# A change to a kernel

A Trainium2 kernel in Tile. Each change is traced through the code before it is run; then its result is given, and at the end why.

## The inputs

From the reference program:

~~~python
D_MODEL = 1024
BATCH = 1
SEQ = 256
DEPTH = 1
GRID_W = 64
CTX_LEN = 256
N_HEADS = 6
QK_NOPE_DIM = 128
QK_ROPE_DIM = 64
V_HEAD_DIM = 128
Q_LORA_RANK = 384
KV_LORA_RANK = 256
MLA_WIDTH = N_HEADS * V_HEAD_DIM
FOURIER_GROUPS = 4
FOURIER_GROUP_DIM = 64
FOURIER_WIDTH = FOURIER_GROUPS * FOURIER_GROUP_DIM
MIX_WIDTH = MLA_WIDTH + FOURIER_WIDTH
IN_PROJ_WIDTH = FOURIER_WIDTH + Q_LORA_RANK + KV_LORA_RANK + QK_ROPE_DIM
ROPE_BASE = 10000.0
Q_BLOCK = 128
N_EXPERTS = 32
TOP_K = 4
D_FF = 1024
SWIGLU_LIMIT = 7.0
SWIGLU_ALPHA = 1.702
EXPERT_BLOCK = 128
RMS_EPS = 1e-6
N_MOD = 6
D_A = D_MODEL // 2
GMLP_GROUPS = 4
GMLP_CHUNK = 128
D_B = D_MODEL // 2
CONV_WIDTH = 31
HEAD_DIM = 64
N_HEADS_2 = D_MODEL // 128
D_C = N_HEADS_2 * HEAD_DIM
MOBA_BLOCK = 256
MOBA_TOPK = 3
Q_CHUNK = 128
N_BRANCH = 3
D_BRANCH = 512
W_IN_COLS = 3 * D_A + 3 * D_B + 4 * D_C + N_BRANCH * D_MODEL
ALPHA = (2 * DEPTH) ** 0.25
BETA = (8 * DEPTH) ** -0.25
LN_EPS = 1e-5
DEPTH_3 = 2
N_MOD_3 = 9
def setup_inputs(seed=0):
    out = dict(first_inputs(seed))
    for name, value in second_inputs(seed + 1).items():
        if name != "x":
            out[name + "_2"] = value
    for name, value in third_inputs(seed + 2).items():
        if name != "x":
            out[name + "_3"] = value
    return out
def setup_inputs(seed=0):
    import zlib
    import numpy as np
    out = dict(_drawn_inputs(seed))
    spreads = {}
    factors = {'norm_ffn_post': 2.742,
     'norm_q_lat': 6.343,
     'b_gate': 8.0,
     'b_up': 8.0,
     'b_down': 8.0,
     'mod_b_3': 5.453,
     'norm_g_3': 3.539,
     'pool_scale_3': 6.277,
     'diff_lambda_3': 8.0,
     'diff_subln_g_3': 7.573}
    for name, (base, spread) in spreads.items():
        noise = np.random.default_rng([zlib.crc32(name.encode()), seed]).standard_normal(out[name].shape)
        drawn = base * np.exp(spread * noise) if base else spread * noise
        out[name] = jnp.asarray(drawn.astype(out[name].dtype))
    for name, factor in factors.items():
        out[name] = (out[name] * factor).astype(out[name].dtype)
    return out
~~~

## The kernel

This version passes the check below. Parts that the changes do not touch are left out, as marked.

~~~python
import math
from contextlib import ExitStack, contextmanager
import numpy as np
import concourse.bass as bass
import concourse.tile as tile
from concourse import mybir
F32 = mybir.dt.float32
F32R = mybir.dt.float32r
I32 = mybir.dt.int32
U32 = mybir.dt.uint32
AF = mybir.ActivationFunctionType
OP = mybir.AluOpType
# ... lines 13 to 15 left out
T = 256
D = 1024
KD = 8
# ... lines 19 to 45 left out
def shape_constants():
# ... lines 47 to 50 left out
    out["sel"] = (p[:, None] % 64 - 32 * (p[None, :] // 64)).astype(f)
# ... lines 52 to 54 left out
    out["iota64"] = np.tile(np.arange(64, dtype=f), (128, 2))
# ... lines 56 to 98 left out
    for g, win in enumerate((2, 4, 8, 16)):
        lo = np.clip(t - win // 2, 0, T)
        hi = np.clip(t + win // 2, 0, T)
        inside = (t[:, None] >= lo[None, :]) & (t[:, None] < hi[None, :])
        band[g] = inside / (hi - lo).astype(f)[None, :] - np.eye(T, dtype=f)
# ... lines 104 to 107 left out
CON_M = ("ident", "sel", "strict", "iota32", "iota64")
# ... lines 109 to 118 left out
def emit(ctx, tc, A, out, dumps=None, upto=99):
    nc = tc.nc
    pe, act, dve, pool, sp = nc.tensor, nc.scalar, nc.vector, nc.gpsimd, nc.sync
    persist = ctx.enter_context(tc.tile_pool(name="persist", bufs=1))
    def pool_of(stack, name):
        return stack.enter_context(tc.tile_pool(name=name, bufs=1, reuse_waits="tile"))
# ... lines 125 to 130 left out
    def mm_tile(name="mm"):
        return bank("mm", name)
    def ac_tile(name="ac"):
        return bank("ac", name)
# ... lines 135 to 139 left out
    vec = persist.tile([128, NVEC], F32, name="vec")
# ... lines 141 to 145 left out
    x = persist.tile([128, KD, T], F32, name="x")
    ones = persist.tile([128, 128], F32, name="ones")
    dve.memset(ones, 1.0)
    unit = persist.tile([128, 32], F32, name="unit")
    dve.memset(unit, 0.0)
    dve.memset(unit[:, 0:1], 1.0)
    eps6 = persist.tile([128, 1], F32, name="eps6")
    dve.memset(eps6, 1e-6)
    eps5 = persist.tile([128, 1], F32, name="eps5")
    dve.memset(eps5, 1e-5)
    ident = persist.tile([128, 128], F32, name="ident")
    sp.dma_start(ident, A["con_m"][:, 0:128])
    con = {}
    def router_constants():
        for n in ("sel", "strict", "iota32", "iota64"):
            o, k = OFF_M[n]
            con[n] = persist.tile([128, k], F32, name="c_" + n)
            sp.dma_start(con[n], A["con_m"][:, o:o + k])
        o, k = ROW["b_router"]
        con["b_r"] = persist.tile([128, k], F32, name="b_r")
        sp.dma_start(con["b_r"], A["rows"][0:1, o:o + k].broadcast_to([128, k]))
    mod1 = persist.tile([128, 2, 48], F32, name="mod1")
    mod3 = persist.tile([128, 2, 72], F32, name="mod3")
    der = persist.tile([128, 192], F32, name="der")
    derp = [0]
    cst3 = persist.tile([128, KD, 32], F32, name="cst3")
# ... lines 172 to 177 left out
    def token_sums(ps, k, last, ap, n):
        for i in range(n // 128):
            pe.matmul(ps[:, i:i + 1], ap[:, i * 128:(i + 1) * 128], ones[:, 0:1], start=k == 0 and i == 0,
                      stop=last, skip_group_check=True)
    def token_rows(ps, small, n):
        for i in range(n // 128):
            pe.transpose(ps[:, i * 128:(i + 1) * 128], small[:, i:i + 1].to_broadcast([128, 128]), ident)
        return ps[:, :n]
    def rms_rstd(tp, xs, dim, n, eps=eps6, sqtag=None, tile=None, keep=None):
        ps = (tile or mm_tile)("nps")
        for k, ap in enumerate(xs):
            if n == T:
                sq = persist.tile([128, n], F32, name="sq", bufs=2)
# ... lines 191 to 194 left out
        sm = persist.tile([128, 8], F32, name="nsm", bufs=4)
# ... lines 196 to 199 left out
        return token_rows(ps, sm[:, 4:8], n)
    def hl_tiles(dims):
        return [persist.tile([128] + dims, F32R, name=n, tag=n) for n in ("hi", "lo")]
    def preload(f):
        t = persist.tile([128, 1], F32, name="pre", bufs=2)
        tc.keep_in_program_order(act.activation(t, eps6, f))
    def transpose(dst, src):
        pe.transpose(dst, src, ident)
    ringA = persist_ring = ctx.enter_context(tc.tile_pool(name="ringA", bufs=1))
# ... lines 209 to 215 left out
        p, tag, bufs = ring["pat"][ring["n"] % len(ring["pat"])]
# ... lines 217 to 227 left out
    def split(dst_hi, dst_lo, src):
        act.activation(dst_hi, src, AF.Copy)
        dve.tensor_tensor(dst_lo, src, dst_hi.bitcast(F32), op=OP.subtract)
# ... lines 231 to 237 left out
    class ModVec:
# ... lines 239 to 270 left out
        def finish(self):
            rows = 32 * self.ng
            sb = persist.tile([128, 512], F32, name="modsb", tag="modsb")
            act.activation(sb[:rows], self.ps[:rows], AF.Copy)
            pt = self.bank("modpt")
            for b in range(4):
                pe.transpose(pt[:, b * rows:(b + 1) * rows], sb[:rows, b * 128:(b + 1) * 128], ident[:rows, :rows])
            v = pt[:, :4 * rows].rearrange("p (b j i) -> p j b i", b=4, i=32)
# ... lines 279 to 281 left out
    def phase1():
        with ExitStack() as st:
            p1 = pool_of(st, "p1")
            ssx = persist.tile([128, 2], F32, name="ssx")
# ... lines 286 to 293 left out
            def mod(r):
                return ModVec(persist, A["w_mod"], 2048 * r, 4, cst, V("b_mod", 16 * r, 16),
# ... lines 296 to 299 left out
            rs = [rms_rstd(p1, [src[:, k, :] for k in range(KD)], D, T, tile=ac_tile, keep=keep)
# ... lines 301 to 320 left out
            kvps = [ac_tile("kv0"), ac_tile("kv1")]
            krps, ups = ac_tile("krp"), mm_tile("up")
            qps = [mm_tile("q0"), mm_tile("q1")]
            for c in range(4):
                for kk in range(2):
                    w = wsplit(win[c][:, kk:kk + 1, :], 1024)
                    for t in w:
                        act.activation(t[:, :, 960:], t[:, :, 896:960].bitcast(F32), AF.Copy)
                    k = 2 * c + kk
                    for s, src in ((1, xc), (0, x)):
                        t = p1.tile([128, T], F32, name="ht", bufs=2)
                        dve.scalar_tensor_tensor(t, src[:, k, :], G1[:, s, k:k + 1], rs[s], op0=OP.mult, op1=OP.mult)
                        hi = hh[0][:, k, s, :]
                        act.activation(hi, t, AF.Identity, bias=mod1[:, s, k:k + 1])
                        dve.scalar_tensor_tensor(hh[1][:, k, s, :], t, mod1[:, s, k:k + 1], hi.bitcast(F32),
                                                 op0=OP.add, op1=OP.subtract)
# ... lines 337 to 347 left out
                    for i in range(2):
                        ht = [t[:, 128 * i:128 * i + 128] for t in hx]
                        mm3(ups[:, i * T:(i + 1) * T], ht, wc(0, 256), f and i == 0, l, skip_group_check=True)
# ... lines 351 to 356 left out
            for i in range(2):
                act.activation(kvl[:, i, :], kvps[i], AF.Copy)
# ... lines 359 to 361 left out
            act.activation(u, v3(ups), AF.Copy)
# ... lines 363 to 372 left out
            def rotate(dst, src_sb):
                ps = mm_tile()
                pe.matmul(ps[:, :T], CA("rope_r"), src_sb, start=True, stop=True)
                t2 = p1.tile([128, T], F32, name="rot", tag="ht", bufs=2)
# ... lines 377 to 389 left out
            for h in range(6):
                ps = ac_tile("kn")
# ... lines 392 to 394 left out
                act.activation(kn[:, h, :], ps, AF.Copy)
            for i in range(4):
                for g in range(2):
                    ps = ac_tile("v")
# ... lines 399 to 403 left out
                    if g:
                        act.activation(vv[:, i, g * 384:(g + 1) * 384], ps[:, :384], AF.Copy)
                    else:
                        dve.tensor_copy(vv[:, i, g * 384:(g + 1) * 384], ps[:, :384])
            for j in range(3):
                w = wsplit(wqr[j], 384)
                ps = mm_tile("qn")
# ... lines 411 to 414 left out
                act.activation(qn[:, 2 * j:2 * j + 2, :], v3(ps), AF.Copy, scale=sc)
                wr = [p1.tile([128, 3, 128], F32R, name=n, tag=n) for n in ("wrhi", "wrlo")]
                for t, d in zip(w, wr):
                    for i in range(2):
                        act.activation(d[:, :, 64 * i:64 * i + 64], t[:, :, 192 * i + 128:192 * i + 192].bitcast(F32),
                                       AF.Copy)
                ps = mm_tile("qr")
# ... lines 422 to 424 left out
                act.activation(qr, ps[:, :T], AF.Copy, scale=sc)
# ... lines 426 to 432 left out
            wor = [load(kcols(A["w_out"], 256 * i, 256), 8, 256) for i in range(4)]
            mix = hl_tiles([KD, T])
            def four():
                ab = p1.tile([128, 2, 2, T], F32, name="ab", tag="kvl")
                for f in range(2):
                    ps = ac_tile("f1")
# ... lines 439 to 443 left out
                    act.activation(ab[:, f].rearrange("p v t -> p (v t)"), ps, AF.Copy)
                    ps = ac_tile("f2")
                    pe.matmul(ps[:, :T], CA("dft_cc"), ab[:, f, 0, :], start=True, stop=False)
                    pe.matmul(ps[:, :T], CA("dft_ss"), ab[:, f, 1, :], start=False, stop=True)
                    fr = p1.tile([128, T], F32, name="fr", tag="ht", bufs=2)
                    act.activation(fr, ps[:, :T], AF.Copy)
                    ps = ac_tile("f3")
                    pe.matmul(ps[:, :T], wf[:, f, :], fr, start=True, stop=True)
                    split(mix[0][:, 6 + f, :], mix[1][:, 6 + f, :], ps[:, :T])
            def scores(h):
                b = 64 * (h % 2)
                out = []
                for i in range(2):
                    ps = mm_tile("S")
                    pe.matmul(ps, qn[:, h, i * 128:(i + 1) * 128], kn[:, h, :], start=True, stop=False)
                    pe.matmul(ps, qrr[b:b + 64, h // 2, i * 128:(i + 1) * 128],
                              kro[b:b + 64].rearrange("p s t -> p (s t)"), start=False, stop=True)
                    out.append(ps)
                return out
            S = scores(0)
            for h in range(6):
                PT = p1.tile([128, 4, T], F32, name="PT", bufs=2)
                cur, S = S, scores(h + 1) if h < 5 else None
                for i in range(2):
                    ps = cur[i]
                    sm = p1.tile([128, 4], F32, name="sm", bufs=4)
                    dve.tensor_reduce(sm[:, 0:1], ps, axis=AX.X, op=OP.max, negate=True)
                    P = p1.tile([128, 512], F32, name="P", bufs=3)
                    act.activation(P, ps, AF.Exp, bias=sm[:, 0:1], accum_out=sm[:, 2:3])
                    dve.reciprocal(sm[:, 3:4], sm[:, 2:3])
                    dve.tensor_scalar(P, P, sm[:, 3:4], None, op0=OP.mult)
                    pt = ac_tile("pt")
                    for k in range(4):
                        transpose(pt[:, k * 128:(k + 1) * 128], P[:, k * 128:(k + 1) * 128])
                    act.activation(PT[:, :, i * 128:(i + 1) * 128], pt.rearrange("p (k q) -> p k q", k=4), AF.Copy)
                ps = ac_tile("av")
                for k in range(4):
                    pe.matmul(ps[:, :T], vv[:, k, h * 128:(h + 1) * 128], PT[:, k, :], start=k == 0, stop=k == 3)
                split(mix[0][:, h, :], mix[1][:, h, :], ps[:, :T])
                if h == 0:
                    four()
            gp = vtile(8)
            dve.tensor_tensor(gp, mod1[:, 0, 16:24], V("norm_attn_post"), op=OP.mult)
            wst = persist.tile([128, KD, 3], F32, name="wst1")
            dve.memset(wst[:, :, 0], 1.0)
            dve.tensor_tensor(wst[:, :, 1], gp, gp, op=OP.mult)
            dve.tensor_copy(wst[:, :, 2], gp)
            router_constants()
            sps = ac_tile("wos")
            v = sps[:, 0:8].rearrange("p (i c) -> p i c", i=2)
            xy = p1.tile([128, KD, T], F32, name="xy", tag="bigc")
            wo, sqs = [], []
            def stats(j):
                for k in (2 * j, 2 * j + 1):
                    for i in range(2):
                        c = slice(i * 128, i * 128 + 128)
                        pe.matmul(v[:, i, 0:2], sqs[j][:, T * (k % 2):T * (k % 2) + T][:, c], wst[:, k, 0:2],
                                  start=k == 0 and i == 0, stop=k == KD - 1, skip_group_check=True)
                        pe.matmul(v[:, i, 2:3], xy[:, k, c], wst[:, k, 2:3], start=False, stop=k == KD - 1,
                                  skip_group_check=True)
            ws = []
            def wo_split(k):
                if k < KD:
                    c = 128 * (k % 2)
                    ws.append(wsplit(wor[k // 2][:, :, c:c + 128], 128))
            wo_split(0)
            wo_split(1)
            preload(AF.Sqrt)
            for j in range(4):
                ps = mm_tile("wo")
                for jj in range(2):
                    k0 = 2 * j + jj
                    o = ps[:, jj * T:(jj + 1) * T]
                    w = ws.pop(0)
                    with ExitStack() as order:
                        if k0:
                            order.enter_context(tc.issue_after(last.ins))
# ... lines 521 to 528 stand in the diff
                sqs.append(sq)
                wo.append(ps)
# ... lines 531 to 538 stand in the diff
            dve.tensor_tensor(cc, cc, r, op=OP.mult)
# ... lines 540 to 550 stand in the diff
    wtiles = {}
    nload = [0]
    def load_upto(n):
        while nload[0] < min(n, 12 * NE):
            e, j = divmod(nload[0], 12)
            W = ("w_gate", "w_up", "w_down")[j // 4]
            wtiles.setdefault(e, [[], [], []])[j // 4].append(load(krows(A[W][e], 2 * (j % 4), 2), 2, 1024))
            nload[0] += 1
    def moe(wo, gp, rr):
        with ExitStack() as st:
            ringB = pool_of(st, "ringB")
            ring["pat"] += [(ringB, "rawb", RB)] * RB
            p = pool_of(st, "pm")
            braw = p.tile([128, 3, 512], F32, name="braw", tag="xg")
            sp.dma_start(braw, A["bexp"].rearrange("p (m n) -> p m n", n=512))
            load_upto(NSLOT)
            G = vtile(8)
            dve.scalar_tensor_tensor(G, mod1[:, 0, 32:40], 1.0, V("norm_ffn_pre"), op0=OP.add, op1=OP.mult)
            hhi, hlo = hl_tiles([2, D])
            h = p.tile([128, KD, T], F32, name="h2", tag="yx")
            lps = ac_tile("lg")
            wr = V("w_router").rearrange("p (k e) -> p k e", e=NE)
            for k in range(KD):
# ... lines 574 to 588 stand in the diff
            zero = p.tile([128, 512], F32R, name="zero", tag="g")
            pool.memset(zero.bitcast(F32), 0.0)
            m8 = p.tile([128, 2, 8], F32, name="m8")
            i8 = p.tile([128, 2, 8], U32, name="i8")
            f8 = p.tile([128, 2, 8], F32, name="f8")
            rk = p.tile([128, 2, 32], F32, name="rk")
            wt = p.tile([128, 2, 32], F32, name="wt")
            sl = p.tile([128, 2, 32], F32, name="sl")
            oh = p.tile([128, 2, 4, 32], F32, name="oh", tag="Sw")
            ex = p.tile([128, 2, 4], F32, name="ex")
            es = p.tile([128, 2, 2], F32, name="es")
            for i in range(2):
                dve.max(m8[:, i, :], lg[:, i, :])
                dve.max_index(i8[:, i, :], m8[:, i, :], lg[:, i, :])
            dve.tensor_copy(f8, i8)
            for i in range(2):
# ... lines 605 to 611 stand in the diff
            pe.matmul(rps[:, 64:96], ones, sl[:, 0, :], start=True, stop=False)
            pe.matmul(rps[:, 64:96], ones, sl[:, 1, :], start=False, stop=True)
            dve.scalar_tensor_tensor(rk, rps[:, 0:64].rearrange("p (i e) -> p i e", i=2), 1.0, sl,
                                     op0=OP.add, op1=OP.mult)
# ... lines 616 to 629 stand in the diff
                dve.tensor_reduce(es[:, :, 0], ex, axis=AX.X, op=OP.add)
                dve.reciprocal(es[:, :, 1], es[:, :, 0])
                dve.tensor_tensor(ex, ex, es[:, :, 1:2].to_broadcast([128, 2, 4]), op=OP.mult)
# ... lines 633 to 644 stand in the diff
            def select(e, s0, sdst, pdst, q=""):
                for i in range(2):
                    if s0:
                        rs = p.tile([128, 1], F32, name="rs", tag="rs" + q, bufs=2)
                        dve.tensor_scalar(rs, rk[:, i, e:e + 1], float(-s0), None, op0=OP.add)
                    else:
                        rs = rk[:, i, e:e + 1]
                    if sdst is not None:
                        dve.tensor_scalar(sdst[:, i, :], con["iota64"][:, :64], rs, None, op0=OP.is_equal)
                    if pdst is not None:
                        n = pdst.shape[2]
                        dve.tensor_scalar(pdst[:, i, :], con["iota64"][:, :n], rs, wt[:, i, e:e + 1],
                                          op0=OP.is_equal, op1=OP.mult)
            def gather(sel, n, xg):
                m = 512 // n
                for d0 in range(0, KD, m):
                    ps = mm_tile("xg")
                    for d in range(m):
                        j = 0
                        for i in range(2):
                            for part in (hhi, hlo):
                                pe.matmul(ps[:, d * n:(d + 1) * n], part[:, i, (d0 + d) * 128:(d0 + d + 1) * 128],
                                          sel[:, i, :], start=j == 0, stop=j == 3)
                                j += 1
                    v = ps.rearrange("p (d s) -> p d s", s=n)
                    if d0 // m % 2:
                        act.activation(xg[:, d0:d0 + m, :], v, AF.Copy)
                    else:
                        dve.tensor_copy(xg[:, d0:d0 + m, :], v)
            def weighted(pw, pet):
                ps = mm_tile("pwt")
                for i in range(2):
                    transpose(ps[:, i * 128:(i + 1) * 128], pw[:, i, :])
                act.activation(pet, ps[:, :T], AF.Copy)
            def bias_mm(ps, bs, m):
                pe.matmul(ps, bs, bhl[:, m, :], start=True, stop=False, skip_group_check=True)
            def ffn(e, xg, bs, ahead):
                ps = []
                for m in range(2):
                    t = mm_tile("gu")
                    bias_mm(t, bs, m)
                    for k in range(KD):
                        for hh in range(2):
                            pe.matmul(t[64 * hh:64 * hh + 64, :], xg[:, k, :],
                                      wtiles[e][m][k // 2][:, k % 2, 512 * hh:512 * hh + 512],
                                      start=False, stop=k == KD - 1, skip_group_check=True)
                        if ahead and k % 2:
                            load_upto(12 * e + 4 * m + k // 2 + 1 + NSLOT)
                    ps.append(t)
                return ps
            def swiglu(ps):
                g = p.tile([128, 512], F32, name="g")
                dve.tensor_scalar(g, ps[0], 7.0, None, op0=OP.min)
                s = p.tile([128, 512], F32, name="sg")
                act.activation(s, g, AF.Sigmoid, scale=1.702)
                dve.tensor_tensor(s, s, g, op=OP.mult)
                u = p.tile([128, 512], F32, name="uu")
                dve.tensor_scalar(u, ps[1], 7.0, -7.0, op0=OP.min, op1=OP.max)
                dve.scalar_tensor_tensor(u, u, 1.0, s, op0=OP.add, op1=OP.mult)
                return u
            def down(e, u, bs, ahead):
                pt = mm_tile("at")
                for b in range(4):
                    transpose(pt[:, b * 128:(b + 1) * 128], u[:, b * 128:(b + 1) * 128])
                at = p.tile([128, 4, 128], F32, name="at")
                act.activation(at, pt.rearrange("p (b s) -> p b s", b=4), AF.Copy)
                y = mm_tile("y")
                bias_mm(y, bs, 2)
                for k in range(KD):
                    for hd in range(2):
                        pe.matmul(y[64 * hd:64 * hd + 64, :], at[:, k % 4, (k // 4) * 64:(k // 4) * 64 + 64],
                                  wtiles[e][2][k // 2][:, k % 2, 512 * hd:512 * hd + 512],
                                  start=False, stop=k == KD - 1, skip_group_check=True)
                    if ahead and k % 2:
                        load_upto(12 * e + 8 + k // 2 + 1 + NSLOT)
                return y
            def combine(ys, pet, r0, r1):
                for dt in range(KD):
                    pe.matmul(acc[dt // 2][:, (dt % 2) * T:(dt % 2) * T + T], ys[r0:r1, dt * 128:(dt + 1) * 128],
                              pet[r0:r1, :], start=False, stop=False, skip_group_check=True)
            def bias_sel(e, q=""):
                bs = p.tile([128, 128], F32R, name="bs", tag="bs" + q, bufs=1 if q else 2)
                dve.tensor_scalar(bs, con["sel"], float(e), None, op0=OP.is_equal)
                return bs
            def evac_y(y, ys, r0):
                act.activation(ys[r0:r0 + 64, 0:512], y[0:64, :], AF.Copy)
                dve.tensor_copy(ys[r0:r0 + 64, 512:], y[64:128, :])
            def overflow(e, cv, blk):
                with tc.If(cv > CAP * blk, preferred_fallthrough_block=False):
                    sel = p.tile([128, 2, 64], F32R, name="So", tag="S")
                    pw = p.tile([128, 2, 128], F32, name="Swo", tag="Sw")
                    dve.memset(pw, 0.0)
                    select(e, CAP * blk, sel, pw[:, :, :64], "o")
                    ov = p.tile([128, 2048], F32, name="ov", tag="yx")
                    xg = ov[:, D:D + 512].rearrange("p (k s) -> p k s", k=KD)
                    gather(sel, 64, xg)
                    pet = ov[:, D + 512:D + 512 + T]
                    weighted(pw, pet)
                    bs = bias_sel(e, "o")
                    y = down(e, swiglu(ffn(e, xg, bs, False)), bs, False)
                    ys = ov[:, 0:D]
                    evac_y(y, ys, 0)
                    combine(ys, pet, 0, 64)
                    if blk < 3:
# ... lines 749 to 756 stand in the diff
            def weighted_pair(e):
                pw = p.tile([128, 2, 128], F32, name="Sw", tag="Sw")
                for j in range(2):
                    select(e + j, 0, None, pw[:, :, 64 * j:64 * j + 64])
                pet = p.tile([128, T], F32, name="pet", tag="pet", bufs=2)
# ... lines 762 to 769 stand in the diff
                overflow(e, cv, 1)
                bs = bias_sel(e)
                j = 64 * (e % 4)
                ps = ffn(e, xg[:, :, j:j + 64], bs, True)
                u = swiglu(ps)
                if pend:
                    combine(*pend)
# ... lines 777 to 784 stand in the diff
                evac_y(y, ys, 64 * (e % 2))
                if e % 2:
                    pend = (ys, pet, 0, 128)
            combine(*pend)
            yx = p.tile([128, KD, T], F32, name="yx", tag="yx")
            gp = vtile(8)
            dve.tensor_tensor(gp, mod1[:, 0, 40:48], V("norm_ffn_post"), op=OP.mult)
            preload(AF.Sqrt)
            ya = [acc[k // 2][:, (k % 2) * T:(k % 2) * T + T] for k in range(KD)]
            r = rms_rstd(p, ya, D, T)
            rs = p.tile([128, T], F32, name="rs", tag="g")
            act.activation(rs, r, AF.Copy)
            xhl = hl_tiles([KD, T])
            for k in range(KD):
                dve.scalar_tensor_tensor(yx[:, k, :], ya[k], gp[:, k:k + 1], rs, op0=OP.mult, op1=OP.mult)
                dve.tensor_tensor(x[:, k, :], x[:, k, :], yx[:, k, :], op=OP.add)
                split(xhl[0][:, k, :], xhl[1][:, k, :], x[:, k, :])
            dump("x2", x)
            return xhl
    class Halves(list):
        def __init__(self, n):
            self.n = n
        def __getitem__(self, i):
            q, k, c = i
            if isinstance(k, slice):
                o = k.start // self.n
                return list.__getitem__(self, o)[q, k.start - o * self.n:k.stop - o * self.n, c]
            return list.__getitem__(self, k // self.n)[q, k % self.n, c]
    class Weights:
        def __init__(self, p, specs):
            self.p, self.specs = p, specs
            self.ready = {}
        def ahead(self, i, n):
            for j in range(i, min(i + n, len(self.specs))):
                self.ready[j] = self.get(j)
        def get(self, i):
            if i in self.ready:
                return self.ready.pop(i)
            ap, k, c = self.specs[i]
            t = load(ap, k, c)
            h = k // 2
            hi, lo = Halves(h), Halves(h)
            for a, b in ((0, h), (h, k)):
                whi, wlo = [self.p.tile([128, 1024], F32R, name=n, tag=n, bufs=m)[:, :h * c].rearrange(
                    "p (k n) -> p k n", n=c) for n, m in (("whi", NHI), ("wlo", NLO))]
                act.activation(whi, t[:, a:b, :], AF.Copy)
                dve.tensor_tensor(wlo, t[:, a:b, :], whi.bitcast(F32), op=OP.subtract)
                hi.append(whi)
                lo.append(wlo)
            return hi, lo
    mods_done = set()
    def mod3_steps(p, groups, dv):
        for i, r in groups:
            ng = 4 if r < 4 else 2
            m = ModVec(p, A["mod_w_3"][i], 2048 * r, ng, cst3, V("mod_b_3", 72 * i + 16 * r, 4 * ng),
                       lambda _: mod3[:, i, 16 * r:16 * r + 4 * ng], 1, md_tile, dv)
            for k in range(KD):
                m.step()
                if k == KD - 1:
                    mods_done.add((i, r))
                yield
    def need_mod(g, i, r):
        while (i, r) not in mods_done:
            next(g)
    side = []
    def pump(n=1):
        for g in list(side):
            for _ in range(n):
# ... lines 853 to 864 left out
    def fm_tiles(W, cis, hl, nk, evacs):
# ... lines 866 to 868 left out
        pss = [mm_tile() for _ in cis]
# ... lines 870 to 885 left out
    def tm_mm(w, hl, nk, evac):
        ps = mm_tile()
# ... lines 888 to 897 left out
    def ln_stats(tp, tiles, dim, eps, n=T):
        ps = mm_tile("lnm")
        for k, ap in enumerate(tiles):
            token_sums(ps, k, k == len(tiles) - 1, ap, n)
        sm = persist.tile([128, 8], F32, name="nsm", bufs=4)
        act.activation(sm[:, 0:n // 128], ps[:, :n // 128], AF.Copy, scale=1.0 / dim)
        mu = token_rows(ps, sm, n)
        for ap in tiles:
            dve.tensor_tensor(ap, ap, mu, op=OP.subtract)
        return rms_rstd(tp, tiles, dim, n, eps=eps)
    def phase2(xhl):
        with ExitStack() as st:
# ... lines 910 to 913 left out
            def add(key, ap, k, c):
                order[key] = len(specs)
                specs.append((ap, k, c))
# ... lines 917 to 946 left out
            def cp(dst, i, **kw):
                return lambda ps: act.activation(dst[:, 2 * i:2 * i + 2, :], v3(ps), AF.Copy, **kw)
            def cpt(dst, i):
                return lambda ps: act.activation(dst[:, :, 256 * i:256 * i + 256], v3(ps), AF.Copy)
# ... lines 951 to 966 left out
            def attention():
                for j in range(4):
                    aps = ac_tile("attn")
                    PTs = []
                    for hh in range(2):
# ... lines 972 to 975 left out
                        pt = ac_tile("pt")
                        ps = ac_tile("S")
                        sm = p.tile([128, 2, 4], F32, name="sm2", bufs=2)
                        for i in range(2):
# ... lines 980 to 986 left out
                            act.activation(P[:, :nk], P[:, :nk], AF.Exp, bias=sm[:, i, 0:1], accum_out=sm[:, i, 1:2])
                            dve.reciprocal(sm[:, i, 2:3], sm[:, i, 1:2])
                            dve.tensor_scalar(P[:, :nk], P[:, :nk], sm[:, i, 2:3], None, op0=OP.mult)
                            for k in range(i + 1):
                                transpose(pt[:, k * T + i * 128:k * T + i * 128 + 128], P[:, k * 128:(k + 1) * 128])
                        act.activation(PT[:, 0, :], pt[:, 0:T], AF.Copy)
                        act.activation(PT[:, 1, 128:], pt[:, T + 128:], AF.Copy)
                        PTs.append(PT)
# ... lines 995 to 1002 left out
                    act.activation(att[:, j, :], aps[:, :T], AF.Copy)
            attn = attention()
            side.append(attn)
# ... lines 1006 to 1031 left out
            side.append(cvn)
            mod0 = mod3_steps(p, [(0, 0)], ())
            side.append(mod0)
# ... lines 1035 to 1050 left out
            for i in range(2):
                dve.tensor_scalar(av[:, i, :], av[:, i, :], mv[:, i, 0:1], mv[:, i, 3:4],
                                  op0=OP.subtract, op1=OP.mult)
# ... lines 1054 to 1059 left out
            for g in range(4):
                ps = ac_tile("z")
# ... lines 1062 to 1065 left out
                dve.tensor_tensor(z, ps[:, :T].rearrange("p (i t) -> p i t", i=2),
                                  rows["sg_b_2"][:, None, g * 128:(g + 1) * 128].to_broadcast([128, 2, 128]), op=OP.add)
# ... lines 1068 to 1071 left out
            def merge_branch(n):
                for c in range(2):
# ... lines 1074 to 1078 left out
                    for jj in range(2):
                        ps = mm_tile()
                        for j2 in range(2):
                            for k in range(4):
                                mm3(ps[:, j2 * T:(j2 + 1) * T], wcols(w, k, 2 * jj + j2), pair(yhl[n], k), k == 0, k == 3)
                        o = slice(4 * c + 2 * jj, 4 * c + 2 * jj + 2)
                        gj = gm[:, 2 * jj:2 * jj + 2, :]
# ... lines 1086 to 1133 left out
            hps, sps = ac_tile("lns0"), ac_tile("lns")
            v = sps[:, 0:16].rearrange("p (i c) -> p i c", i=2)
            first = [True]
            def shifted(i, srow):
                c = slice(2 * i, 2 * i + 2)
                dve.tensor_tensor(x[:, c, :], x[:, c, :], srow[:, None, :].to_broadcast([128, 2, T]), op=OP.subtract)
# ... lines 1140 to 1149 left out
            for i in range(4):
                w = W.get(order["o", i])
                ps = mm_tile()
# ... lines 1153 to 1162 left out
                if i == 1:
                    sm = p.tile([128, 8], F32, name="lnsh")
                    act.activation(sm[:, 0:2], hps[:, 0:2], AF.Copy, scale=1.0 / 512)
                    act.activation(srow, token_rows(hps, sm, T), AF.Copy)
            preload(AF.Sqrt)
# ... lines 1168 to 1173 left out
            dve.scalar_tensor_tensor(va, v[:, :, 4], 1.0 / D, q, op0=OP.mult, op1=OP.subtract)
# ... lines 1175 to 1178 left out
            dve.scalar_tensor_tensor(e, mu, cs[:, 2:3], v[:, :, 2], op0=OP.mult, op1=OP.subtract)
# ... lines 1180 to 1185 left out
            rps, rps2 = ac_tile("lnr0"), ac_tile("lnr1")
            mrow, rrow = token_rows(rps[:, 0:T], mu, T), token_rows(rps[:, T:], rstd, T)
            r2row = token_rows(rps2, r2, T)
            hhl = hl_tiles([KD, T])
            for k in range(KD):
                z = p.tile([128, T], F32, name="lnz", tag="z", bufs=2)
                dve.tensor_tensor(z, x[:, k, :], mrow, op=OP.subtract)
# ... lines 1193 to 1196 left out
                dve.scalar_tensor_tensor(hhl[1][:, k, :], z, sh[:, k:k + 1], hhl[0][:, k, :].bitcast(F32),
                                         op0=OP.add, op1=OP.subtract)
            dump("x3", x)
            return hhl
    def phase3(hhl):
        with ExitStack() as st:
            p = pool_of(st, "p3")
            specs = []
            def ffn_specs(i, f):
                gu, dn = A["ffn_w_gu_3"][i, f], A["ffn_w_down_3"][i, f]
                b = len(specs)
                for c in range(11):
                    specs.append((kcols(gu, 256 * c, 256), 8, 256))
                    specs.append((kcols(gu, FF3 + 256 * c, 256), 8, 256))
                    specs.append((krows(dn, 2 * c, 2), 2, 1024))
# ... lines 1212 to 1215 left out
            specs.append((A["pool_w_3"].rearrange("g (k p) n -> p (g k) n", p=128), 8, 256))
# ... lines 1217 to 1219 left out
            for c in range(4):
                for n in range(3):
                    specs.append((kcols(A["diff_w_qkv_3"], 1024 * n + 256 * c, 256), 8, 256))
            ob = len(specs)
            for c in range(4):
                specs.append((kcols(A["diff_w_o_3"], 256 * c, 256), 8, 256))
# ... lines 1226 to 1230 left out
            last = {}
            @contextmanager
            def behind():
                with ExitStack() as es:
                    for ins in last.values():
                        es.enter_context(tc.issue_after(ins.ins))
                    yield
            class Norm:
                def __init__(self, gain):
                    self.gain, self.n = gain, 0
                    self.ps = mm_tile("nps")
# ... lines 1242 to 1253 left out
                def rows(self):
                    sm = persist.tile([128, 8], F32, name="nsm", bufs=4)
                    act.activation(sm[:, 0:2], self.ps[:, 0:2], AF.Sqrt, bias=eps6, scale=1.0 / D)
                    dve.reciprocal(sm[:, 4:6], sm[:, 0:2])
                    return token_rows(self.ps, sm[:, 4:6], T)
            def modulate(i, s, norm):
# ... lines 1260 to 1264 left out
                for k in range(KD):
                    t = p.tile([128, T], F32, name="ht", bufs=2)
                    dve.scalar_tensor_tensor(t, x[:, k, :], G[:, k:k + 1], r, op0=OP.mult, op1=OP.mult)
                    hi = hhl[0][:, k, :]
                    last["act"] = act.activation(hi, t, AF.Identity, bias=sh[:, k:k + 1])
                    last["dve"] = dve.scalar_tensor_tensor(hhl[1][:, k, :], t, sh[:, k:k + 1], hi.bitcast(F32),
                                                           op0=OP.add, op1=OP.subtract)
            def ffn3(i, f, norm, ahead=2, beside=0):
# ... lines 1273 to 1275 left out
                acc = [ac_tile(f"fa{j}") for j in range(4)]
# ... lines 1277 to 1315 left out
                preload(AF.Sqrt)
# ... lines 1317 to 1324 left out
            def pool_mix(norm):
# ... lines 1326 to 1331 left out
                with behind():
                    norm = Norm(gs)
                    w = W.get(pb)
                    for g in range(4):
                        z = p.tile([128, 2, T], F32, name="pz", bufs=2)
                        g2 = slice(2 * g, 2 * g + 2)
                        tm_mm([t[:, g2, :] for t in w], [t[:, g2, :] for t in hhl], 2,
                              lambda ps: act.activation(z, v3(ps), AF.Copy))
                        ps = ac_tile("pm")
# ... lines 1341 to 1348 left out
            def diff_mix(norm):
# ... lines 1350 to 1354 left out
                lam = p.tile([128, 4, 64], F32, name="lam", tag="ht", bufs=2)
# ... lines 1356 to 1362 left out
                act.activation(ls[:, 2:4], ls[:, 0:2], AF.Exp)
                dve.tensor_tensor(ls[:, 4:5], ls[:, 3:4], ls[:, 2:3], op=OP.subtract)
# ... lines 1365 to 1371 left out
                def head(h):
                    q, kk = (qk[h // 2, n][:, h % 2, :] for n in range(2))
                    ps = [ac_tile("S0"), ac_tile("S1")]
                    P = [p.tile([128, 2, T], F32, name=n, tag=n, bufs=2) for n in ("P30", "P31")]
                    sm = p.tile([128, 2, 2, 4], F32, name="sm3", bufs=2)
                    for c in range(2):
# ... lines 1378 to 1382 left out
                        for i in range(2):
                            act.activation(P[c][:, i, :], ps[c][:, i * T:(i + 1) * T], AF.Exp, bias=sm[:, c, i, 0:1],
                                           accum_out=sm[:, c, i, 1:2])
                        dve.reciprocal(sm[:, c, :, 2], sm[:, c, :, 1])
                    pt = ac_tile("pt")
                    for i in range(2):
# ... lines 1389 to 1392 left out
                        for k in range(2):
                            transpose(pt[:, k * T + i * 128:k * T + i * 128 + 128], P[0][:, i, k * 128:(k + 1) * 128])
                    aTs[h] = p.tile([128, 2, T], F32, name="aT", bufs=3)
                    act.activation(aTs[h], v3(pt), AF.Copy)
                def values(c):
                    po = ac_tile("o")
# ... lines 1399 to 1403 left out
                    act.activation(o, v3(po), AF.Copy)
# ... lines 1405 to 1408 left out
                def qk_tile(c, n):
                    dst = p.tile([128, 2, T], F32, name="qk", tag=f"qk{n}", bufs=2)
                    qk[c, n] = dst
                    def ev(ps):
                        raw_ = p.tile([128, 2, T], F32, name="qraw")
                        act.activation(raw_, v3(ps), AF.Copy, scale=1.0 if n else 0.125)
                        rp = mm_tile("rot")
                        pe.matmul(rp, cb["rope2_r"], raw_, start=True, stop=True)
                        t2 = p.tile([128, 2, T], F32, name="rt")
                        bc = lambda m: cb[m][:, None, :].to_broadcast([128, 2, T])
# ... lines 1419 to 1422 left out
                for c in range(4):
# ... lines 1424 to 1430 left out
                    tm_tiles(W, qb + 3 * c + 2, hhl, 8,
                             lambda ps, c=c: act.activation(vt[:, :, 256 * c:256 * c + 256], v3(ps), AF.Copy))
# ... lines 1433 to 1436 left out
                for c in (2, 3):
                    norm.sums(c - 2)
                    w = W.get(ob + c)
                    ps = mm_tile()
# ... lines 1441 to 1443 left out
                    if c == 3:
                        W.ahead(ob + 4, 2)
                        preload(AF.Sqrt)
# ... lines 1447 to 1452 left out
            side.append(mods)
# ... lines 1454 to 1483 left out
def layout(inp):
# ... lines 1485 to 1489 left out
    for n in VEC:
# ... lines 1491 to 1497 left out
        cols.append(v)
# ... lines 1499 to 1517 left out
def kernel(**inputs):
# ... lines 1519 to 1523 left out
    A = {n: nc.dram_tensor(f"in_{n}_dram", a.shape, mybir.dt.from_np(a.dtype), kind="ExternalInput").ap()
# ... lines 1525 to 1531 left out
~~~

## The check

Each version is built for the chip and then run in the instruction-level simulator with its race detector on. The run must end, and the outputs must be finite and agree with the reference within bounds. A version can fail by a data race, a semaphore race, a deadlock, NaN or inf, wrong values, a read of memory that it has not written, or a refusal by the build. The simulator fills memory that was never written with NaN and refuses most reads of bytes that still belong to an earlier tile. Tile gives a tile its slot at its first write; tiles of one tag take their slots in the order in which the code first writes them, while other ready work may be reordered; a deadlock over slots is found when the kernel is built.

## Change 1, to the kernel above

~~~diff
--- before.py
+++ after.py
@@ -521,8 +521,8 @@
                         for k in range(KD):
                             last = mm3(o, [t[:, k, :] for t in w], [t[:, k, :] for t in mix], k == 0, k == KD - 1)
                     wo_split(k0 + 2)
-                if j:
-                    stats(j - 1)
+                    if j and not jj:
+                        stats(j - 1)
                 sq = p1.tile([128, 512], F32, name="ysq", tag=("kvsq", "kvl")[j % 2])
                 act.activation(sq, ps, AF.Square)
                 dve.tensor_tensor(xy[:, 2 * j:2 * j + 2, :], x[:, 2 * j:2 * j + 2, :], v3(ps), op=OP.mult)
@@ -531,8 +531,12 @@
             stats(3)
             t = persist.tile([128, 2, 6], F32, name="wot")
             r, r2, bb, cc = (t[:, :, i] for i in range(4))
+            rps = ac_tile("wor")
+            rr = persist.tile([128, 512], F32, name="rr", tag="modsb")
             act.activation(r, v[:, :, 0], AF.Sqrt, bias=eps6, scale=1.0 / D)
             dve.reciprocal(r, r)
+            token_rows(rps[:, 0:T], r, T)
+            act.activation(rr[:, 0:T], rps[:, 0:T], AF.Copy)
             dve.tensor_tensor(bb, v[:, :, 2], r, op=OP.mult)
             dve.scalar_tensor_tensor(bb, bb, 2.0, ssx, op0=OP.mult, op1=OP.add)
             dve.tensor_tensor(cc, v[:, :, 1], r, op=OP.mult)
@@ -540,11 +544,8 @@
             dve.tensor_tensor(cc, cc, bb, op=OP.add)
             act.activation(r2, cc, AF.Sqrt, bias=eps6, scale=1.0 / D)
             dve.reciprocal(r2, r2)
-            rps = ac_tile("wor")
-            token_rows(rps[:, 0:T], r, T)
             token_rows(rps[:, T:], r2, T)
-            rr = persist.tile([128, 512], F32, name="rr", tag="modsb")
-            act.activation(rr, rps, AF.Copy)
+            act.activation(rr[:, T:], rps[:, T:], AF.Copy)
             ring_use()
             load_upto(RA)
             return wo, gp, rr
@@ -574,15 +575,29 @@
                 y = p.tile([128, T], F32, name="y1", tag=("sg", "uu")[k % 2])
                 dve.scalar_tensor_tensor(y, wo[k // 2][:, (k % 2) * T:(k % 2) * T + T], gp[:, k:k + 1], rr[:, 0:T],
                                          op0=OP.mult, op1=OP.mult)
-                last = (pool if k % 2 else dve).tensor_tensor(x[:, k, :], x[:, k, :], y, op=OP.add)
+                last = (pool if k % 4 else dve).tensor_tensor(x[:, k, :], x[:, k, :], y, op=OP.add)
                 dve.scalar_tensor_tensor(h[:, k, :], x[:, k, :], G[:, k:k + 1], rr[:, T:], op0=OP.mult, op1=OP.mult)
                 act.activation(h[:, k, :], h[:, k, :], AF.Identity, bias=mod1[:, 0, 24 + k:25 + k])
                 for i in range(2):
                     pe.matmul(lps[:, i * 32:(i + 1) * 32], h[:, k, i * 128:(i + 1) * 128], wr[:, k, :],
                               start=k == 0 and i == 0, stop=k == KD - 1, skip_group_check=True)
-            preload(AF.Exp)
             dump("x1", x)
             dump("h2", h)
+            bhl = p.tile([128, 3, 512], F32R, name="bhl")
+            pts = []
+            for b in range(2):
+                for i in range(2):
+                    pt = mm_tile("ht")
+                    for k in range(4):
+                        transpose(pt[:, k * 128:(k + 1) * 128], h[:, 4 * b + k, i * 128:(i + 1) * 128])
+                    hi = hhi[:, i, b * 512:(b + 1) * 512]
+                    act.activation(hi, pt, AF.Copy)
+                    pts.append((hlo[:, i, b * 512:(b + 1) * 512], pt, hi))
+            bhi = p.tile([128, 3, 512], F32R, name="bhi", tag="yx")
+            act.activation(bhi, braw, AF.Copy)
+            act.activation(bhl[0:64], braw[0:64], AF.Copy)
+            pool.tensor_tensor(bhl[64:128], braw[64:128], bhi[64:128].bitcast(F32), op=OP.subtract)
+            preload(AF.Exp)
             lg = p.tile([128, 2, 32], F32, name="lgs")
             dve.tensor_tensor(lg, lps[:, :64].rearrange("p (i e) -> p i e", i=2),
                               con["b_r"][:, None, :].to_broadcast([128, 2, 32]), op=OP.add)
@@ -605,7 +620,7 @@
                 dve.tensor_tensor(oh[:, i], con["iota32"][:, None, :].to_broadcast([128, 4, 32]),
                                   f8[:, i, 0:4, None].to_broadcast([128, 4, 32]), op=OP.is_equal)
                 dve.tensor_reduce(sl[:, i, :], oh[:, i].rearrange("p j e -> p e j"), axis=AX.X, op=OP.add)
-            rps = mm_tile("rk")
+            rps = ac_tile("rk")
             pe.matmul(rps[:, 0:32], con["strict"], sl[:, 0, :], start=True, stop=True)
             pe.matmul(rps[:, 32:64], ones, sl[:, 0, :], start=True, stop=False)
             pe.matmul(rps[:, 32:64], con["strict"], sl[:, 1, :], start=False, stop=True)
@@ -616,14 +631,8 @@
             dve.tensor_scalar(rk, rk, -1.0, None, op0=OP.add)
             cnt = p.tile([1, 32], I32, name="cnt")
             dve.tensor_copy(cnt, rps[0:1, 64:96])
-            for b in range(2):
-                for i in range(2):
-                    pt = mm_tile("ht")
-                    for k in range(4):
-                        transpose(pt[:, k * 128:(k + 1) * 128], h[:, 4 * b + k, i * 128:(i + 1) * 128])
-                    hi = hhi[:, i, b * 512:(b + 1) * 512]
-                    act.activation(hi, pt, AF.Copy)
-                    dve.tensor_tensor(hlo[:, i, b * 512:(b + 1) * 512], pt, hi.bitcast(F32), op=OP.subtract)
+            for lo, pt, hi in pts:
+                dve.tensor_tensor(lo, pt, hi.bitcast(F32), op=OP.subtract)
             def gates():
                 dve.tensor_tensor(ex, m8[:, :, 0:4], m8[:, :, 0:1].to_broadcast([128, 2, 4]), op=OP.subtract)
                 act.activation(ex, ex, AF.Exp)
@@ -633,12 +642,6 @@
                 for i in range(2):
                     dve.tensor_tensor(oh[:, i], oh[:, i], ex[:, i, :, None].to_broadcast([128, 4, 32]), op=OP.mult)
                     dve.tensor_reduce(wt[:, i, :], oh[:, i].rearrange("p j e -> p e j"), axis=AX.X, op=OP.add)
-            bhl = p.tile([128, 3, 512], F32R, name="bhl")
-            bhi = p.tile([128, 3, 512], F32R, name="bhi", tag="yx")
-            with tc.issue_after(last.ins):
-                pool.tensor_copy(bhi, braw)
-                pool.tensor_copy(bhl[0:64], braw[0:64])
-                pool.tensor_tensor(bhl[64:128], braw[64:128], bhi[64:128].bitcast(F32), op=OP.subtract)
             acc = [ac_tile(f"acc{i}") for i in range(3)] + [md_tile("acc3")]
             for t in acc:
                 pe.matmul(t, zero[:, 0:128], zero, start=True, stop=False, skip_group_check=True)
@@ -749,8 +752,10 @@
                         overflow(e, cv, blk + 1)
             def gather_batch(b):
                 sel = p.tile([128, 2, 256], F32R, name="S", tag="S")
-                for j in range(4):
-                    select(4 * b + j, 0, sel[:, :, 64 * j:64 * j + 64], None)
+                for i in range(2):
+                    dve.tensor_tensor(sel[:, i].rearrange("p (j s) -> p j s", j=4),
+                                      con["iota64"][:, None, :64].to_broadcast([128, 4, 64]),
+                                      rk[:, i, 4 * b:4 * b + 4, None].to_broadcast([128, 4, 64]), op=OP.is_equal)
                 xg = p.tile([128, KD, 256], F32, name="xg", tag="xg")
                 gather(sel, 256, xg)
                 return xg
@@ -762,8 +767,6 @@
                 weighted(pw, pet)
                 return pet
             xg = gather_batch(0)
-            gates()
-            pet = weighted_pair(0)
             pend = None
             for e in range(NE):
                 cv = nc.values_load(cnt[0:1, e:e + 1], min_val=0, max_val=T)
@@ -777,8 +780,9 @@
                     pend = None
                 if e % 2 == 0:
                     ys = p.tile([128, D], F32, name="ys")
-                    if e:
-                        pet = weighted_pair(e)
+                    if not e:
+                        gates()
+                    pet = weighted_pair(e)
                 if e % 4 == 3 and e + 1 < NE:
                     xg = gather_batch(e // 4 + 1)
                 y = down(e, u, bs, True)
~~~

### Trace

1. The hunks, in order.
 - (a) `stats(j - 1)` moves inside the `jj` loop, guarded by `if j and not jj`.
 - (b) `rps = ac_tile("wor")` and `rr` (tag `modsb`) are made earlier. The two 256-column halves are transposed and copied separately.
 - (c) The residual add goes to `pool` for `k % 4` nonzero. The four `ht` transposes and hi copies move ahead of routing, and `pts` holds four mm banks. `bhi` (tag `yx`) and `bhl[0:64]` are now written by ACT. `preload(AF.Exp)` moves later.
 - (d) `rk` goes from an mm bank to an ac bank.
 - (e) The hlo subtracts run from `pts`.
 - (f) The old `bhl`/`bhi` block under `issue_after(last.ins)` is removed.
 - (g) `gather_batch` builds the selector with two DVE compares.
 - (h) `gates()` and `weighted_pair(0)` leave the place before the expert loop. They now run inside it at e = 0, just after `ys` is created.

2. Hunk (a). For j = 0 nothing runs. For j = 1, `stats(0)` is issued after the jj = 0 product and reads `sqs[0]` and `xy[:, 0:2]`, both written in trip 0. For j = 3 it is `stats(2)`, and the unchanged `stats(3)` follows the loop. Does an open group in `ps` suffer? The jj = 0 group ends with `k == KD - 1` before stats starts, and stats writes `sps`, another tile. `sq` at j = 2 reuses tag `kvsq` after `stats(0)` was traced at j = 1. This place is clean.

3. Hunk (b). `token_rows(rps[:, 0:T], r, T)` follows the reciprocal that makes `r`. ACT copies columns 0 to 255 into `rr`, and PE then writes columns 256 to 511 of the same bank. Is that a bank conflict? It is a pair of engines on one tile, which Tile orders through its bank-level dependencies. The second copy fills `rr[:, T:]`, so all 512 columns are written before `moe` reads `rr[:, 0:T]` and `rr[:, T:]`. No other `modsb` tile is created between the old and new positions.

4. Hunk (c), Pool adds. k = 1, 2, 3, 5, 6, 7 go to Pool and 0, 4 to DVE. Operands `x` and `y` are SBUF tiles; the PSUM read of `wo` stays on DVE. The Trainium skill's PSUM page bars GpSimd from PSUM, and no Pool operand is there, `braw`, `bhi` and `bhl` included. Legal.

5. Four live `ht` banks: do they fit? `wo.append(ps)` already keeps four mm tiles alive from the projection until the residual loop, so at least four mm slots exist. Each `wo` is last read in that loop, before the transposes. Until `for lo, pt, hi in pts` no further mm tile is written, because `rk` became `ac_tile("rk")`. Nothing there can stall the hi copies.

6. `bhi` shares tag `yx` with `h`. Its first write, `act.activation(bhi, braw, AF.Copy)`, stands after the last reader of `h`, the transposes. `braw` (tag `xg`) is read by ACT and Pool before `xg` is first written in `gather_batch(0)`. The removed `issue_after` only ordered Pool; the data dependencies remain, and `bhl` is complete on 0:64 and 64:128.

7. Hunk (g). `con["iota64"]` is 128 wide, and `[:, None, :64]` broadcasts to [128, 4, 64]. `rk[:, i, 4b:4b+4, None]` broadcasts to the same shape. The output `sel[:, i]` viewed as (j s) is 4 × 64 = 256. Unselected tokens have rk = 0 − 1 = −1 and match no slot. The values equal those of the four old `select` calls.

8. Hunk (h). Which tiles does `gates()` touch? It updates `oh[:, i]`, and `dve.tensor_reduce(wt[:, i, :], oh[:, i]...)` is the only printed write of `wt`. `oh` is `tag="Sw"` in pool `p`, made by `pool_of` with `bufs=1`; its tile call gives no `bufs`, so there is one `Sw` slot.

9. Trip e = 0, in code order: `values_load`, then `overflow(e, cv, 1)`, `bias_sel`, `ffn`, `swiglu`, then `ys`, `gates()`, `weighted_pair(0)`. Does `overflow` need anything gates makes? Its body is traced whatever `cv` turns out to be: `pw = p.tile([128, 2, 128], F32, name="Swo", tag="Sw")`, `dve.memset(pw, 0.0)`, then `select(e, CAP * blk, sel, pw[:, :, :64], "o")`. With `pdst` given, select reads `wt[:, i, e:e + 1]` as its second scalar.

10. So at e = 0 two things are wrong.
 - `wt` is read by the overflow body before any instruction in code order has written it. In the old code `gates()` stood before the loop and closed this.
 - The first write of `Swo` wants the single `Sw` slot. `oh` holds it until its last accessors, the multiply and reduce in `gates()`, which are now traced later.

11. Could the scheduler run gates ahead of the If and free the slot? The reduce writes `wt`, and the select inside the If reads `wt` earlier in code order, so the reduce must come after that read. The select writes into `pw`, so it comes after `dve.memset(pw, 0.0)`. That memset waits for the release of `oh`, and the release waits for the reduce. The chain is memset `pw` → release of `oh` → reduce into `wt` → select in the If → memset `pw`: a cycle. An If is also scheduled as one unit, so nothing can slip between its instructions.

12. Does the cycle depend on run-time counts? No: the slot allocation is for the traced code, so even data in which expert 0 never overflows meets it. Later experts are harmless, since `wt` and `oh` would be done by e = 1.

13. Weighing. Hunks (a) to (g) hold up. Hunk (h) carries one certain fault with two faces: the wait over the `Sw` slot, found when the kernel is built, and the read of unwritten `wt`, which would show as a refused or NaN read if the program got that far. The build comes before the run, so the slot is met first. The forecast is a build that finds a deadlock, with an unwritten-read complaint about `wt` as the nearest alternative.

Verdict before the run: it deadlocks (chance of passing: 3 in 100).

### Result

The version deadlocked.

~~~text
DeadlockException: Deadlock detected!
Tile raw_2244 (needed by I-2245, InstDMACopy from kernel.py::222) is waiting for a slot of tag 'raw' (without tag= or offset=, a tile's tag is its name) of pool 'ringA' (bufs=5); all of that tag's slots are held by raw_1605, raw_1607, raw_1609, raw_1611, raw_1613.
Tile bs_3270 (needed by I-3271, InstTensorScalarPtr from kernel.py::730) is waiting for a slot of tag 'bs' (without tag= or offset=, a tile's tag is its name) of pool 'pm' (bufs=2); all of that tag's slots are held by bs_2236, bs_2763.
Tile Swo_1842 (needed by I-1840, BassTileConditionalBlock from kernel.py::736) is waiting for a slot of tag 'Sw' of pool 'pm' (bufs=1); all of that tag's slots are held by oh_1748.
Tile rawb_2276 (needed by I-2277, InstDMACopy from kernel.py::222) is waiting for a slot of tag 'rawb' (without tag= or offset=, a tile's tag is its name) of pool 'ringB' (bufs=11); all of that tag's slots are held by rawb_1624, rawb_1626, rawb_1628, rawb_1630, rawb_1632, rawb_1634, rawb_1636, rawb_1638, rawb_1640, rawb_1642, rawb_1644.
If the tiles on a line above must be live at the same time, raise bufs= for their tag or give some of them another tag.
  line 1531, in kernel: with tile.TileContext(nc) as tc, ExitStack() as ctx:
~~~

## Trying a fix

Steps 8 to 12 found it: `Swo_1842`, needed by the conditional block I-1840, waits for the one `Sw` slot of `pm`, held by `oh_1748` until the moved `gates()`. The waits for `raw_2244`, `bs_3270` and `rawb_2276` likely only queue behind that block.

~~~diff
--- before.py
+++ after.py
@@ -768,4 +768,5 @@
                 return pet
             xg = gather_batch(0)
+            gates()
             pend = None
             for e in range(NE):
@@ -781,6 +782,4 @@
                 if e % 2 == 0:
                     ys = p.tile([128, D], F32, name="ys")
-                    if not e:
-                        gates()
                     pet = weighted_pair(e)
                 if e % 4 == 3 and e + 1 < NE:
~~~

With `gates()` before the loop, `wt` is written before the first overflow block reads it, and `oh` can give up `Sw` before `Swo` is written. `weighted_pair(0)` stays in trip 0, where it takes the same place as in the other even trips; its `pet` is first used by the `combine` in trip 2. The remaining risk is a fault in hunks (a) to (g) that the deadlock hid, chiefly in the bank counts, which rest on left-out lines. Chance of passing: 88 in 100.

The patched version passed the check.

The run confirms that `gates()` before the loop ends the deadlock and that hunks (a) to (g) pass together; it tests none of them alone, and the patched version was not run on a chip. The patch cures the fault. It gives up the part of hunk (h) that put `gates()` behind the first expert's `ffn`, while `weighted_pair(0)` stays in the loop. Trip 0 just before `overflow(e, cv, 1)` would be another place for the call.

## Why change 1 failed

The deciding rule is that tiles of one tag share its `bufs` slots and a slot is free only after the last access to the tile in it; the code's `tag="Sw"` with `bufs=1`, and the message, give the count. Before the change, `gates()` stood ahead of the loop, so its accesses to `oh` and its write of `wt` came before every overflow block in code order.

On a chip. The build stops while the instructions are being ordered, so no program exists and nothing reaches a chip.

The trace in hindsight. Steps 8 to 11 decided it. The message confirms the slot and its holder; the `wt` edge in step 11 is not named there. Step 5 rests on a bank helper that is left out, inferring from `wo` that four mm slots exist; the patched version passing with the same four `ht` tiles agrees. The read of `wt` before any write is closed in the patched version as well, because `gates()` again precedes the loop; as a separate failure it was not run. Step 13 says too simply that this read would show if the program got that far: it stands under `tc.If(cv > CAP * blk, ...)`, so a run would meet it only where the count of expert 0 passes `CAP`, whose value is in lines left out. The patched version also keeps the hunks that the trace cleared in steps 2 to 7.

To carry over. When a block that finishes with a tile is moved later, list the tiles it is last to touch and their tags, then check whether anything it now follows, conditional bodies included, takes a slot of the same tag or reads what the block writes.
